# A change to a kernel

A Trainium2 kernel in raw Bass. Each change is traced through the code before it is run; then its result is given, and at the end why.

## The inputs

From the reference program:

~~~python
D_MODEL = 1024
BATCH = 1
SEQ = 256
DEPTH = 2
CHUNK = 64
N_MIXERS = 4
N_A = len(range(0, DEPTH, N_MIXERS))
N_B = len(range(1, DEPTH, N_MIXERS))
N_C = len(range(2, DEPTH, N_MIXERS))
N_D = len(range(3, DEPTH, N_MIXERS))
EPS = 1e-6
Q_BLOCK = 128
MLA_HEADS = 16
MLA_NOPE = 64
MLA_ROPE = 32
MLA_QK = MLA_NOPE + MLA_ROPE
MLA_V = 64
MLA_Q_RANK = 384
MLA_KV_RANK = 256
ROPE_BASE = 10000.0
ML_HEADS = 4
ML_QK = D_MODEL // 8
ML_V = D_MODEL // 4
GATE_CAP = 15.0
GLA_HEADS = 4
GLA_K = D_MODEL // 8
GLA_V = D_MODEL // 4
GLA_GATE_RANK = 16
GLA_TAU = 16.0
CONV_WIDTH = 31
D_FF = 4 * D_MODEL
N_A_LAYERS = DEPTH // 2
N_B_LAYERS = DEPTH - N_A_LAYERS
D_FF_2 = 2816
CONV_WIDTH_2 = 3
N_HEADS = 16
N_KV_GROUPS = 4
HEADS_PER_GROUP = N_HEADS // N_KV_GROUPS
HEAD_DIM = D_MODEL // N_HEADS
N_BRANCH = 3
CMP_BLOCK = 32
CMP_STRIDE = 16
CMP_HIDDEN = 2 * HEAD_DIM
SLC_BLOCK = 64
N_SELECT = 16
WINDOW = 512
N_BUCKETS = 32
MAX_EXACT = N_BUCKETS // 2
MAX_DISTANCE = 4096
NEG = -1e30
def setup_inputs(seed=0):
    out = dict(first_inputs(seed))
    for name, value in second_inputs(seed + 1).items():
        if name != "x":
            out[name + "_2"] = value
    return out
def setup_inputs(seed=0):
    import zlib
    import numpy as np
    out = dict(_drawn_inputs(seed))
    spreads = {}
    factors = {'norm_mix': 2.83,
     'mla_q_norm': 8.0,
     'mla_kv_norm': 8.0,
     'mla_q_gain': 8.0,
     'mla_k_gain': 8.0,
     'mlstm_head_norm': 6.938,
     'ffn1_norm_2': 8.0,
     'mix_norm_2': 3.63,
     'ffn2_norm_2': 21.486,
     'attn_q_norm_2': 27.336,
     'kv_norm_2': 26.603,
     'k_norm_2': 23.448,
     'cmp_pe_k_2': 106.845,
     'cmp_pe_v_2': 199.555,
     'rel_bias_2': 29.062}
    for name, (base, spread) in spreads.items():
        noise = np.random.default_rng([zlib.crc32(name.encode()), seed]).standard_normal(out[name].shape)
        drawn = base * np.exp(spread * noise) if base else spread * noise
        out[name] = __import__('jax').numpy.asarray(drawn.astype(out[name].dtype))
    for name, factor in factors.items():
        out[name] = (out[name] * factor).astype(out[name].dtype)
    return out
~~~

## The kernel

This version passes the check below. Parts that the changes do not touch are left out, as marked.

~~~python
from contextlib import ExitStack
import numpy as np
import concourse.bass as bass
from concourse import mybir
F32 = mybir.dt.float32
F32R = mybir.dt.float32r
ACT = mybir.ActivationFunctionType
ALU = mybir.AluOpType
AX_X = mybir.AxisListType.X
P = 128
S = 256
TB = S // P
D = 1024
KD = D // P
BLK = 8
TILE = BLK * P
RING = 4
# ... lines 18 to 21 left out
H, NOPE, ROPE, VD = 16, 64, 32, 64
# ... lines 23 to 31 left out
G, HG, DH = 4, 4, 64
# ... lines 33 to 51 left out
for _name, _n in [("mix_0", 8), ("ffn_0", 8), ("mix_1", 8), ("ffn_1", 8), ("pre_0", 8), ("mid_0", 8), ("post_0", 8),
                  ("kvn", 8), ("pre_1", 8), ("mid_1", 8), ("post_1", 8), ("q_norm", KQ), ("kv_norm", KKV),
# ... lines 54 to 92 left out
    for tb in range(TB):
# ... lines 94 to 96 left out
def build(nc, x_in, tiles, vecs, rows, consts, rel_bias, w1c_k, w1c_v, w2c_k, w2c_v, y_out):
    ctx = ExitStack()
    with ctx:
        def sb(name, shape, dt=F32):
            return ctx.enter_context(nc.sbuf_tensor(name, shape, dt))
        def sem(name):
            return ctx.enter_context(nc.semaphore(name))
# ... lines 104 to 118 left out
        eps = sb("eps", [P, 1])
        std = sb("std", [P, 64])
        rstd = sb("rstd", [P, 64])
# ... lines 122 to 127 left out
        bias = sb("bias", [P, H * S])
# ... lines 129 to 137 left out
        def part(at, n):
            return arena[:, at:at + n]
        psum = ctx.enter_context(nc.psum_tensor("psum", [P, 8 * BANK], F32))
        def bank(b, a=0, z=BANK, p=slice(None)):
            return psum[p, b * BANK + a:b * BANK + z]
# ... lines 143 to 146 left out
        STAT, RB = 4, 5
        tile_loaded = [sem(f"tile_loaded{s}") for s in range(RING)]
        hi_ready, lo_ready = sem("hi_ready"), sem("lo_ready")
        tile_done = sem("tile_done")
        out_read = sem("out_read")
        half_ready = sem("half_ready")
        x_loaded, loaded = sem("x_loaded"), sem("loaded")
        n_gates = sem("n_gates")
        const_ready = sem("const_ready")
        ssq_ready = sem("ssq_ready")
        stat_done, std_ready = sem("stat_done"), sem("std_ready")
        sq_ready = sem("sq_ready")
        xhi_ready, xs_ready = sem("xhi_ready"), sem("xs_ready")
        hhi_ready, hs_ready = sem("hhi_ready"), sem("hs_ready")
        sil_ready = sem("sil_ready")
        r_scaled, x_ready = sem("r_scaled"), sem("x_ready")
        dve_step = sem("dve_step")
        stored = sem("stored")
        row_ready = sem("row_ready")
        bias_done, bias_out, bias_in = sem("bias_done"), sem("bias_out"), sem("bias_in")
        head_sq, head_sum, head_std = sem("head_sq"), sem("head_sum"), sem("head_std")
        head_k, a_mask, a_rope = sem("head_k"), sem("a_mask"), sem("a_rope")
        a_keys, pool_step = sem("a_keys"), sem("pool_step")
        a_st, a_turn, a_qkT, a_s, a_max, a_exp = (sem(f"a_{n}") for n in ("st", "turn", "qkT", "s", "max", "exp"))
        a_pT, a_pTs, a_pv, a_o = (sem(f"a_{n}") for n in ("pT", "pTs", "pv", "o"))
        o_turn = {n: sem(f"turn_{n}") for n in ("o_a", "o_m", "o_n")}
        m_gates, m_tanh, m_rows, m_at, m_cols, m_floor, m_bcd, m_st, m_logw, m_exp, m_ptd = (
            sem(f"m_{n}") for n in ("gates", "tanh", "rows", "at", "cols", "floor", "bcd", "st", "logw", "exp", "ptd"))
        m_one_, m_num, m_hd, m_sqd, m_stdd, m_gated = (sem(f"m_{n}") for n in ("one", "num", "hd", "sqd", "stdd", "gated"))
# ... lines 176 to 183 stand in the diff
        half0, hid0, sil0, n_half, n_hid, n_sil = {}, {}, {}, 0, 0, 0
        SCALED = ["down_0", "down_1", "out_0", "out_1", "out_2", "out_3"]
        for name, _, outs in STAGES:
            half0[name], hid0[name], sil0[name] = n_half, n_hid, n_sil
            kind = name.split("_")[0]
            if kind == "up" or name in SCALED:
                n_half += outs
            n_hid += {"up": outs, "glu": outs // 2, "cin": outs // 3}.get(kind, 0)
            n_sil += {"glu": outs // 2}.get(kind, 0)
        RES = [n for n, _, _ in STAGES if n.split("_")[0] in ("wo", "down", "out", "cout")]
# ... lines 194 to 252 left out
        m_o = part(4128, TB * D)
# ... lines 254 to 258 left out
        m_h = part(9856, TB * D)
# ... lines 260 to 272 left out
                                         *(part(c_at + 3840 + 64 * j, G * NC) for j in (2, 3, 4)))
        nq_tok = part(0, TB * D)
        no_tok = part(2048, TB * D)
        n_gate = part(4096, TB * 3 * H)
        n_sq = part(4224, TB * 512)
        n_r = part(6272, TB * H)
        n_ss = part(6304, TB * H)
# ... lines 280 to 286 stand in the diff
        n_mn, n_ri, n_sc = ([part(13504 + 16 * j + 4 * w, 4) for w in range(4)] for j in range(3))
        n_cl = [part(13568 + H * NC * tb, H * NC) for tb in range(TB)]
        n_cmx, n_crs, n_csc = (part(14048 + TB * H * j, TB * H) for j in range(3))
        n_cpT = arena[0:G * NC, 14144:14144 + 2 * S]
        NORMS = ["mix_0", "cq", "ffn_0", "mix_1", "ffn_1", "pre_0", "mid_0", "post_0", "kvn", "mid_1", "post_1"]
        NEXT = dict(zip(RES, NORMS[2:]))
        TO_ROWS = [n for n in NORMS if n not in ("cq", "mid_1")]
        TO_COLUMNS = ["mix_0", "cq", "mix_1", "kvn", "mid_1"]
        SUMS = [n for n in NORMS if n != "cq"]
        STAT0 = {n: j + 1 for j, n in enumerate(NORMS)}
        SSQ0 = {n: (KD + 1) * j for j, n in enumerate(SUMS)}
        STD0, n_std = {}, 0
        for name in NORMS:
            n_std += (name in TO_ROWS) + (name in TO_COLUMNS) + (name == "cq")
            STD0[name] = n_std
        XS0, n_xs = {}, 0
        for name in ["mix_0", "cq", "o_a", "ffn_0", "mix_1", "o_m", "ffn_1", "pre_0", "mid_0", "post_0", "kvn", "pre_1", "mid_1",
# ... lines 304 to 338 left out
        def _(pool):
            pool.memset(ones[:, :], 1.0).then_inc(const_ready, 1)
            pool.memset(eps[:, :], EPS).then_inc(const_ready, 1)
# ... lines 342 to 347 left out
            def stage(h, first):
                def cols(t, size):
                    return t.rearrange("p (t c) -> p t c", t=TB)[:, :, h * size:(h + 2) * size].rearrange("p t (h d) -> p t h d", h=2)
                def then(ins):
                    then.n += 1
                    ins.then_inc(pool_step, 1)
                    pool.wait_ge(pool_step, then.n)
                then.n = first
                qs, ks = (t[h // 2 % 2].rearrange("p (t h d) -> p t h d", t=TB, h=2) for t in (q_st, k_st))
                rk = cols(rstd[:, 2 * H:4 * H], 1)
# ... lines 358 to 380 left out
            for h in range(H):
                both = n_sum2[h % 2].rearrange("p (t d) -> p t d", t=TB)
                br = n_br[h % 4].rearrange("p (t b d) -> p t b d", t=TB, b=2)
                pool.wait_ge(n_od, h + 1)
                pool.tensor_tensor(both, br[:, :, 0, :], br[:, :, 1, :], ALU.add).then_inc(n_added, 1)
                pool.wait_ge(n_co, 1 + h // 8)
# ... lines 387 to 389 left out
        def _(act):
            def split(t, q=0):
                if isinstance(q, int) and t + RING * q >= N_TILES:
                    return
                s = t % RING
                act.wait_ge(tile_loaded[s], (q + (t // RING + 1)) * 16)
                if t >= RING:
                    act.wait_ge(tile_done, q * RING + (t + 1 - RING))
                act.activation(w_hi[s][:, :], raw[s][:, :], ACT.Copy).then_inc(hi_ready, 1)
            def root(name):
                act.wait_ge(stat_done, STAT0[name])
                if name in TO_ROWS:
                    act.activation(stdb[:, :], bank(RB, 0, S), ACT.Sqrt, bias=eps[:, 0:1], scale=1.0 / D).then_inc(std_ready, 1)
                if name in TO_COLUMNS:
                    for col, size in [(4, Q_RANK), (6, KV_RANK)] if name == "cq" else [(0, D)]:
                        act.activation(std[:, col:col + TB], bank(STAT, col, col + TB), ACT.Sqrt, bias=eps[:, 0:1],
                                       scale=1.0 / size).then_inc(std_ready, 1)
            def split_x(dst, src, gain):
                act.activation(dst, src, ACT.Copy, scale=gain).then_inc(xhi_ready, 1)
            def used(name, tiles_, first=0):
                for t in range(TILE0[name] + first, TILE0[name] + tiles_):
                    split(t + RING)
            def residual_one(name):
                t0, o0, gain = TILE0[name], OUT0[name], VEC[NEXT[name]]
                act.preload_act_table(ACT.Sqrt)
                with act.Fori(0, KD // 4) as i:
                    for u in range(4):
# ... lines 417 to 420 left out
                        split(t0 + u + RING, i)
            def residual(name, per, outs=KD):
# ... lines 423 to 426 left out
                def four(i):
                    for u in range(4):
                        b = (o0 + u) % 4
                        for j in range(per - 1):
                            split(t0 + u * per + j + RING, i * per)
# ... lines 432 to 434 left out
                        split(t0 + u * per + per - 1 + RING, i * per)
# ... lines 436 to 442 left out
                else:
                    act.preload_act_table(ACT.Sqrt)
                    with act.Fori(0, outs // 4) as i:
                        four(i)
            def up(name):
                t0, o0 = TILE0[name], OUT0[name]
                with act.Fori(0, FF1 // 4) as i:
                    for u in range(4):
# ... lines 451 to 454 left out
                        split(t0 + u + RING, i)
                        act.wait_ge(out_read, i * 4 + (o0 + u + 1))
                        act.activation(at(hs, i * (8 * S) + u * 2 * S, S), fsum[b][:, :], ACT.Copy).then_inc(hhi_ready, 1)
            def glu(name, between=None):
                t0, o0 = TILE0[name], OUT0[name]
                between = between or {}
                def four(i):
                    for u in range(4):
                        split(t0 + u + RING, i)
# ... lines 464 to 477 left out
            def conv():
                name = "cin"
                t0, o0 = TILE0[name], OUT0[name]
                with act.Fori(0, KD // 4) as i:
                    for u in range(12):
                        split(t0 + u + RING, i * 3)
# ... lines 484 to 487 left out
            def mla():
                root("mix_0")
# ... lines 490 to 497 left out
                root("cq")
# ... lines 499 to 505 left out
                split(tq)
# ... lines 507 to 509 left out
                split(tq + 1)
                act.wait_ge(head_k, 1)
                act.activation(std[:, 2 * H:4 * H], ss[:, 2 * H:4 * H], ACT.Sqrt, bias=eps[:, 0:1], scale=1.0 / QK).then_inc(head_std, 1)
                split(tq + 2)
# ... lines 514 to 516 left out
                split(tq + 3)
                split(tq + 4)
# ... lines 519 to 521 left out
                split(tv)
                split(tv + 1)
# ... lines 524 to 526 left out
                def exps(i, u):
                    act.wait_ge(a_max, i * 4 + (u + 1))
                    for tb, (a, z) in enumerate([(0, P), (P, 3 * P)]):
                        act.activation(prob[u % 2][:, a:z], bank(score_bank[u % 2], a, z), ACT.Exp, scale=at(rstd, i * 4 + (tb * H + u), 1),
                                       bias=nmx[u][:, tb:tb + 1], accum_out=rsum[u][:, tb:tb + 1]).then_inc(a_exp, 1)
# ... lines 532 to 539 left out
                act.activation(std[:, 0:2 * H], ss[:, 0:2 * H], ACT.Sqrt, bias=eps[:, 0:1], scale=1.0 / QK).then_inc(head_std, 1)
# ... lines 541 to 547 left out
            def out_hi(name, chunks=range(KD), gain=None):
                for k in chunks:
                    act.wait_ge(o_turn[name], k + 1)
                    act.activation(hi_part(os_, k), bank(5 + k % 3, 0, S), ACT.Copy,
                                   scale=1.0 if gain is None else vec[:, gain + k:gain + k + 1]).then_inc(xhi_ready, 1)
            def mlstm():
                root("mix_1")
# ... lines 555 to 557 left out
                act.activation(m_ti, m_ti, ACT.Tanh, scale=1.0 / GATE_CAP).then_inc(m_tanh, 1)
                act.activation(m_tf, m_tf, ACT.Tanh, scale=1.0 / GATE_CAP).then_inc(m_tanh, 1)
                act.wait_ge(m_tanh, 2)
                act.activation(m_nb, m_tf, ACT.Exp, scale=-GATE_CAP).then_inc(m_tanh, 1)
                act.wait_ge(m_tanh, 3)
                act.activation(m_tf, m_nb, ACT.Ln, bias=ones[0:MH, 0:1]).then_inc(m_tanh, 1)
                used("mqk", 8, 2)
                def floors():
                    act.wait_ge(m_cols, 1)
                    act.activation(m_col[:, TB * MH:], m_col[:, TB * MH:], ACT.Exp).then_inc(m_floor, 1)
                def exps(h):
                    act.wait_ge(m_logw, h + 1)
                    act.activation(m_w[h], m_w[h], ACT.Exp).then_inc(m_exp, 1)
                def squares(h):
                    act.wait_ge(m_hd, h + 1)
                    for tb in range(TB):
# ... lines 574 to 576 left out
                        act.activation(m_sq, m_h[:, tb * D + h * MV:tb * D + (h + 1) * MV], ACT.Square,
# ... lines 578 to 580 left out
                def gates(g):
                    for tb in range(TB):
                        o = OUT0["mo"] + 2 * g + tb
                        act.wait_ge(tile_done, TILE0["mo"] + 4 * g + 4)
                        act.wait_ge(out_read, o)
                        act.activation(m_o[:, tb * D + g * 512:tb * D + (g + 1) * 512], bank(o % 4), ACT.Sigmoid,
                                       scale=rstd[:, tb:tb + 1]).then_inc(out_read, 1)
                def roots():
                    act.wait_ge(m_sqd, TB * MH)
                    act.activation(m_sr, m_ss, ACT.Sqrt, bias=eps[:, 0:1], scale=1.0 / MV).then_inc(m_stdd, 1)
                between = {("mv", 2): [floors, lambda: exps(0)], ("mv", 3): [lambda: exps(1)], ("mv", 4): [lambda: exps(2)],
                           ("mv", 5): [lambda: exps(3)], ("mo", 1): [lambda: squares(0)],
                           ("mo", 2): [lambda: squares(1), lambda: squares(2)], ("mo", 3): [lambda: squares(3), roots],
                           ("mo", 4): [lambda: gates(0)], ("mo", 5): [lambda: out_hi("o_m", range(3), VEC["head_norm"])],
                           ("mo", 6): [lambda: out_hi("o_m", [3], VEC["head_norm"])]}
                for name in ("mv", "mo"):
                    for j in range(8):
                        if (name, j) == ("mo", 7):
                            gates(1)
                        split(TILE0[name] + j + RING)
# ... lines 601 to 603 left out
            def nsa_kv():
                root("kvn")
# ... lines 606 to 616 left out
            def key_roots():
                act.wait_ge(c_sum, 2)
                act.activation(std[:, 8:8 + 16], c_ss, ACT.Sqrt, bias=eps[:, 0:1], scale=1.0 / DH).then_inc(c_std, 1)
            def compressed_hidden():
                act.wait_ge(c_bias, 1)
                for j in range(2):
                    act.activation(c_hid[j], bank(4, j * P, j * P + G * NC), ACT.Gelu_apprx_tanh, bias=c_pe[:, j:j + 1]).then_inc(c_gelu, 1)
            def compressed_squares():
                act.wait_ge(c_kc, 1)
                act.activation(c_kcsq, bank(6, 0, G * NC), ACT.Square).then_inc(c_kcsqd, 1)
            def compressed_roots():
                act.wait_ge(c_kcss, 1)
# ... lines 629 to 648 stand in the diff
                        act.wait_ge(n_sum, 2)
# ... lines 650 to 660 stand in the diff
                        act.activation(n_qTa[:, (2 * g + b) * 512:(2 * g + b + 1) * 512], bank(4 + b), ACT.Copy).then_inc(n_qTd, 1)
                def compressed_exps(g):
                    act.wait_ge(n_clog, g + 1)
                    for tb, c in enumerate((NC0, NC)):
                        cl = n_cl[tb].rearrange("p (h c) -> p h c", h=H)[:, 8 * g:8 * g + 8, 0:c]
                        act.activation(cl, cl, ACT.Exp, scale=-1.0).then_inc(n_cexp, 1)
                def compressed_turned(g):
                    act.wait_ge(n_cT, g + 1)
                    for tb in range(TB):
                        act.activation(n_cpT[:, tb * S:(tb + 1) * S], bank(4 + tb, 0, S, slice(0, G * NC)), ACT.Copy).then_inc(n_cTs, 1)
                def exps(k, e):
# ... lines 672 to 675 left out
                    for tb, (a, z) in enumerate([(0, P), (P, 3 * P)]):
                        for br in range(2):
                            m = 2 * tb + br
                            ins = act.activation(n_p[e][:, br * 384 + a:br * 384 + z], n_l[e][:, br * 384 + a:br * 384 + z], ACT.Exp,
                                                 scale=-1.0, bias=n_mn[h % 4][:, m:m + 1])
                    ins.then_inc(n_exp, 1)
                def probs_turned(k, e):
                    h = 2 * k + e
                    if k:
                        act.wait_ge(n_pv, h - 1)
                    for br in range(2):
# ... lines 687 to 713 stand in the diff
            act.wait_ge(const_ready, 3)
            for k in range(KD):
                split_x(hi_part(xs, k), x[:, k * S:(k + 1) * S], vec[:, VEC["mix_0"] + k:VEC["mix_0"] + k + 1])
                if k == KD // 2:
                    split(1)
            split(2)
            for k in range(KD):
                if k == KD // 2:
                    split(3)
# ... lines 723 to 727 left out
            root("ffn_0")
# ... lines 729 to 732 left out
            root("ffn_1")
            up("up_1")
            residual("down_1", 4)
            root("pre_0")
            glu("glu_0")
            residual("out_0", FF2_TILES)
            root("mid_0")
            conv()
            residual_one("cout")
            root("post_0")
# ... lines 743 to 749 left out
            for g in range(P // COPIES):
                act.dma_start(bias[g * COPIES:(g + 1) * COPIES, :].rearrange("p (h s) -> p h s", h=H),
# ... lines 752 to 755 left out
            root("post_1")
# ... lines 757 to 759 left out
        def _(dve):
            steps = Steps()
            def then(ins):
                dve.wait_ge(dve_step, steps.mark(ins))
# ... lines 764 to 772 left out
                dve.tensor_tensor(w_lo[s][:, :], raw[s][:, :], hi_of(w_hi[s][:, :]), ALU.subtract).then_inc(lo_ready, 1)
            def clear_sums(name):
                dve.memset(ssq[:, :], 0.0).then_inc(ssq_ready, 1)
            def norm(name):
                dve.wait_ge(std_ready, STD0[name])
                if name in TO_ROWS:
                    then(dve.reciprocal(rb[:, :], stdb[:, :]))
                if name in ("ffn_0", "ffn_1", "mid_0"):
# ... lines 781 to 790 stand in the diff
                    clear_sums(SUMS[SUMS.index(name) + 1])
            def rest_x(dst, src, gain, hi, count):
                dve.wait_ge(xhi_ready, count)
                dve.scalar_tensor_tensor(out=dst, in0=src, scalar=gain, in1=hi_of(hi), op0=ALU.mult, op1=ALU.subtract).then_inc(xs_ready, 1)
            def rest_all(name, dst):
                for k in range(KD):
                    g = VEC[name] + k
                    rest_x(lo_part(dst, k), x[:, k * S:(k + 1) * S], vec[:, g:g + 1], hi_part(dst, k), XS0[name] + k + 1)
# ... lines 799 to 808 left out
            def token_major(name, outs, dst, tiles_, col=0):
                for o in range(outs):
# ... lines 811 to 817 left out
                    dve.tensor_scalar(d, src, rstd[:, col + o % 2:col + o % 2 + 1], None, ALU.mult).then_inc(out_read, 1)
# ... lines 819 to 940 left out
            def mla():
# ... lines 942 to 960 left out
                def up_kv(name, dst, g):
                    for tb in range(TB):
# ... lines 963 to 966 left out
                        dve.tensor_scalar(dst[:, tb * n + g * 512:tb * n + (g + 1) * 512], bank((OUT0[name] + 2 * g + tb) % 4),
                                          rstd[:, col:col + 1], None, ALU.mult).then_inc(out_read, 1)
                dve.wait_ge(a_rope, 1)
                for tb in range(TB):
                    ins = dve.tensor_scalar(kr_tok[:, tb * ROPE:(tb + 1) * ROPE], bank(7, tb * ROPE, (tb + 1) * ROPE), rstd[:, tb:tb + 1],
# ... lines 972 to 987 left out
                dve.reciprocal(rstd[:, 2 * H:4 * H], std[:, 2 * H:4 * H]).then_inc(a_keys, 1)
# ... lines 989 to 997 left out
                then(dve.reciprocal(rstd[:, 0:2 * H], std[:, 0:2 * H]))
                then(dve.tensor_scalar(rstd[:, 0:2 * H], rstd[:, 0:2 * H], QK ** -0.5, None, ALU.mult))
                def maxima(i, u):
# ... lines 1001 to 1005 left out
                    r = rstd[:, 0:2 * H].rearrange("p (t h) -> p t h", t=TB)
# ... lines 1007 to 1009 left out
                def outputs(i, u):
                    dve.wait_ge(a_exp, i * 8 + 2 * (u + 1))
                    then(dve.reciprocal(rinv[u], rsum[u]))
# ... lines 1013 to 1030 left out
            def mlstm():
# ... lines 1032 to 1065 left out
                def values(g):
                    v4 = m_v.rearrange("p (t h c) -> p t h c", t=TB, h=MH)
                    for tb in range(TB):
                        dve.wait_ge(tile_done, TILE0["mv"] + 4 * g + 4)
                        dve.tensor_scalar(v4[:, tb, 2 * g:2 * g + 2, 0:MV], bank((OUT0["mv"] + 2 * g + tb) % 4).rearrange("p (h c) -> p h c", h=2),
                                          rstd[:, tb:tb + 1], None, ALU.mult).then_inc(out_read, 1)
                def head(h):
# ... lines 1073 to 1081 left out
                    then(dve.reciprocal(m_dn[h], m_dn[h]))
                    for tb in range(TB):
                        ins = dve.tensor_scalar(m_h[:, tb * D + h * MV:tb * D + (h + 1) * MV], bank(b + tb, 0, MV), m_dn[h][:, tb:tb + 1],
                                                None, ALU.mult)
                    ins.then_inc(m_hd, 1)
                def gate(g):
                    for tb in range(TB):
                        dve.wait_ge(out_read, OUT0["mo"] + 2 * g + tb + 1)
                        for h in (2 * g, 2 * g + 1):
                            out = m_h[:, tb * D + h * MV:tb * D + (h + 1) * MV]
                            ins = dve.scalar_tensor_tensor(out=out, in0=out, scalar=m_r[:, tb * MH + h:tb * MH + h + 1],
                                                           in1=m_o[:, tb * D + h * MV:tb * D + (h + 1) * MV], op0=ALU.mult, op1=ALU.mult)
# ... lines 1094 to 1108 left out
                then(dve.reciprocal(m_r, m_sr))
# ... lines 1110 to 1132 left out
            def keys():
                dve.wait_ge(c_std, 1)
                then(dve.reciprocal(c_r, std[:, 8:8 + 16]))
# ... lines 1136 to 1153 left out
            def compressed():
                dve.wait_ge(c_kcstdd, 1)
                then(dve.reciprocal(c_kcr, c_kcstd))
# ... lines 1157 to 1170 left out
            def nsa():
                gate4 = n_gate.rearrange("p (t h b) -> p t h b", t=TB, b=3)
                b4 = bias[:, :].rearrange("p (h a b) -> p h a b", h=H, b=CSTRIDE)
# ... lines 1174 to 1176 left out
                def gates():
                    dve.wait_ge(n_gates, 1)
                    then(dve.tensor_scalar(n_gate, n_gate, 1.0, None, ALU.add))
                    then(dve.reciprocal(n_gate, n_gate))
                def evacuate(g):
                    for tb in range(TB):
                        dve.wait_ge(tile_done, TILE0["nq"] + 4 * g + 4)
                        dve.tensor_scalar(nq_tok[:, tb * D + g * 512:tb * D + (g + 1) * 512], bank((OUT0["nq"] + 2 * g + tb) % 4),
                                          n_nr8[:, tb:tb + 1], None, ALU.mult).then_inc(out_read, 1)
                def query_sums(g):
                    for tb in range(TB):
                        dve.wait_ge(n_sqd, 2 * g + tb + 1)
# ... lines 1189 to 1195 stand in the diff
                        dve.tensor_tensor(q, q, r.unsqueeze(2).to_broadcast([P, 8, DH]), ALU.mult).then_inc(n_scaled, 1)
                def compressed_logits(g):
                    dve.wait_ge(n_cs, g + 1)
                    views = [(cl3[tb][:, 8 * g:8 * g + 8, 0:c], c, first) for tb, (c, first) in enumerate(((NC0, 9), (NC, 1)))]
                    for tb, (cl, c, first) in enumerate(views):
                        raw_ = bank(6, tb * P, (tb + 1) * P).rearrange("p (j x) -> p j x", j=4)[:, :, 0:2 * NC]
                        ins = dve.tensor_tensor(cl.rearrange("p (j e) c -> p j e c", e=2),
                                                raw_.rearrange("p j (e c) -> p j e c", e=2)[:, :, :, 0:c],
# ... lines 1204 to 1211 left out
                    ins.then_inc(n_clog, 1)
                def compressed_scales(g):
                    dve.wait_ge(n_cexp, 2 * g + 2)
                    mine = slice(8 * g, 8 * g + 8)
                    for tb, c in enumerate((NC0, NC)):
                        ins = dve.tensor_reduce(crs3[:, tb, mine], cl3[tb][:, mine, 0:c], AX_X, ALU.add)
                    then(ins)
                    then(dve.reciprocal(crs3[:, :, mine], crs3[:, :, mine]))
                    then(dve.tensor_tensor(csc3[:, :, mine], crs3[:, :, mine], gate4[:, :, mine, 0], ALU.mult))
                    valid = const("valid", 0, TB).unsqueeze(2).to_broadcast([P, TB, 8])
                    then(dve.tensor_tensor(csc3[:, :, mine], csc3[:, :, mine], valid, ALU.mult))
                def compressed_outputs(g):
                    dve.wait_ge(n_cpv, g + 1)
                    for tb in range(TB):
                        ins = dve.tensor_tensor(no4[:, tb, 8 * g:8 * g + 8], bank(6 + tb).rearrange("p (h d) -> p h d", d=DH),
                                                csc3[:, tb, 8 * g:8 * g + 8].unsqueeze(2).to_broadcast([P, 8, DH]), ALU.mult)
                    ins.then_inc(n_co, 1)
                def logits(k, e):
# ... lines 1230 to 1233 left out
                    for tb, (a, z) in enumerate([(0, P), (P, 3 * P)]):
                        table = bias[:, h * S + (P if tb == 0 else 0):(h + 1) * S]
                        for br in range(2):
                            m = 2 * tb + br
                            ins = dve.tensor_tensor_reduce(out=n_l[e][:, br * 384 + a:br * 384 + z], in0=bank(2 * e + br, a, z), in1=table,
                                                           scale=1.0, scalar=3.0e38, op0=ALU.add, op1=ALU.min,
                                                           accum_out=n_mn[h % 4][:, m:m + 1])
                    ins.then_inc(n_log, 1)
                def outputs(k, e):
                    h = 2 * k + e
                    dve.wait_ge(n_pv, h + 1)
                    pv = bank(6 + e, 0, 4 * (DH + 1)).rearrange("p (n c) -> p n c", c=DH + 1)
                    ri, sc = n_ri[h % 4], n_sc[h % 4]
                    then(dve.reciprocal(ri.unsqueeze(2), pv[:, :, DH:]))
                    then(dve.tensor_tensor(sc.rearrange("p (t b) -> p t b", b=2), ri.rearrange("p (t b) -> p t b", b=2),
                                           gate4[:, :, h, 1:3], ALU.mult))
                    if h >= 4:
                        dve.wait_ge(n_added, h - 3)
# ... lines 1252 to 1283 stand in the diff
            clear_sums("mix_0")
            for k in range(KD):
                dve.wait_ge(sq_ready, k + 1)
                dve.wait_ge(ssq_ready, k + 1)
                dve.tensor_tensor(ssq[:, :], ssq[:, :], ASQ[:, k * S:(k + 1) * S], ALU.add).then_inc(ssq_ready, 1)
            dve.wait_ge(loaded, 16 * 3)
            dve.wait_ge(const_ready, 3)
            norm("mix_0")
# ... lines 1292 to 1315 left out
            norm("mid_1")
# ... lines 1317 to 1322 left out
        def _(pe):
# ... lines 1324 to 1335 left out
            def sums(name):
                if name == "cq":
                    pe.wait_ge(sq_ready, SQ0["cq"] + 1)
                    for tb in range(TB):
                        for k in range(KQ + KKV):
                            col, first, last = (4, 0, KQ - 1) if k < KQ else (6, KQ, KQ + KKV - 1)
                            ins = pe.matmul(bank(STAT, col + tb, col + tb + 1), ASQ[:, k * S + tb * P:k * S + (tb + 1) * P], ones[:, 0:1],
                                            start=k == first, stop=k == last)
                else:
# ... lines 1345 to 1349 left out
                    if name in TO_COLUMNS:
                        for tb in range(TB):
                            ins = pe.matmul(bank(STAT, tb, tb + 1), ssq[:, tb * P:(tb + 1) * P], ones[:, 0:1], start=True, stop=True)
                ins.then_inc(stat_done, 1)
# ... lines 1354 to 1456 left out
            def turn_outputs(name, src, ready, chunks=range(KD)):
                pe.wait_ge(*ready)
                for k in chunks:
                    if k >= 3:
                        pe.wait_ge(xs_ready, XS0[name] + k - 2)
                    for tb in range(TB):
                        ins = pe.transpose(bank(5 + k % 3, tb * P, (tb + 1) * P), src[:, tb * D + k * P:tb * D + (k + 1) * P], ident)
                    ins.then_inc(o_turn[name], 1)
            def mla():
# ... lines 1466 to 1474 left out
                def turn(i, u):
# ... lines 1476 to 1509 left out
                turn(0, 0)
                turn(0, 1)
# ... lines 1512 to 1514 left out
                turn(0, 2)
                scores(0, 1)
                turn_probs(0, 0)
                heads_loop(pe, lambda i, u: ahead(turn, i, u, 3), lambda i, u: ahead(scores, i, u, 2), values,
# ... lines 1519 to 1587 left out
            def nsa():
                def turn_queries(g):
                    pe.wait_ge(n_scaled, 2 * g + 2)
                    if g:
                        pe.wait_ge(n_pTd, 4)
                    for j in range(4):
                        for tb in range(TB):
                            col = j % 2 * S + tb * P
                            ins = pe.transpose(bank(4 + j // 2, col, col + P), nq_tok[:, tb * D + (4 * g + j) * P:][:, 0:P], ident)
                    ins.then_inc(n_turn, 1)
# ... lines 1598 to 1604 stand in the diff
                            ins = pe.matmul(bank(6, tb * P + j * 32, tb * P + j * 32 + 2 * NC), n_qTa[:, at_:at_ + P],
                                            kcT[:, j % 2 * 2 * NC:(j % 2 + 1) * 2 * NC], start=True, stop=True)
                    ins.then_inc(n_cs, 1)
# ... lines 1608 to 1615 stand in the diff
                            ins = pe.transpose(bank(4 + tb, j * P, (j + 1) * P, slice(0, G * NC)), n_cl[tb][:, cols:cols + G * NC], ident)
# ... lines 1617 to 1624 stand in the diff
                                            start=True, stop=True)
                    ins.then_inc(n_cpv, 1)
                def scores(k):
                    pe.wait_ge(n_qTd, 2 if k < 4 else 4)
                    if k:
                        pe.wait_ge(n_log, 2 * k)
                    for br in range(2):
                        for q0, q1, k1, at_ in ((0, P, P, 0), (P, S, S, P)):
                            for e in range(2):
                                rows = slice(e * DH, (e + 1) * DH)
                                key0 = (br * 2 + k % 2) * S
                                ins = pe.matmul(bank(2 * e + br, at_, at_ + k1), n_qTa[rows, k * S + q0:k * S + q1],
                                                kT[rows, key0:key0 + k1], start=True, stop=True)
                    ins.then_inc(n_s, 1)
                def turn_probs(k, e):
                    h = 2 * k + e
                    pe.wait_ge(n_exp, h + 1)
# ... lines 1642 to 1653 stand in the diff
                        ins.then_inc(n_pT, 1)
                def values(k, e):
                    h, w = 2 * k + e, (2 * k + e) % G
# ... lines 1657 to 1665 stand in the diff
                            for n, (block, sb_) in enumerate(blocks):
                                ins = pe.matmul(bank(6 + e, at_, at_ + DH + 1), n_pTs[e][:, br * 384 + block * P:br * 384 + (block + 1) * P],
                                                vtok3[:, (sb_ * 2 + br) * G + w, :], start=n == 0, stop=n == len(blocks) - 1)
                    ins.then_inc(n_pv, 1)
                feature("ngate", 1, "mid_1", norm_="mid_1")
# ... lines 1671 to 1695 stand in the diff
            def after(event, first):
                return lambda c: (event, first + c + 1)
            mla()
            residual_one("wo_a", os_, after(xs_ready, XS0["o_a"]), turn_others("o_a", o_tok, (a_o, H)))
            feature("up_0", FF1, "ffn_0", norm_="ffn_0")
            residual("down_0", FF1 // BLK, FF1, hs, after(hs_ready, hid0["up_0"]))
            mlstm()
# ... lines 1703 to 1738 left out
_OUT = ((D, S), "float32")
def kernel(**inputs):
# ... lines 1741 to 1748 left out
    kv = a["w_kv_2"].reshape(D, 3, 2, G, DH)
# ... lines 1750 to 1756 left out
    stream = [
# ... lines 1758 to 1764 left out
        glu[0], out[0], feature_tiles(interleave(w_cin[:, D:2 * D], w_cin[:, 2 * D:], w_cin[:, :D])),
        feature_tiles(a["conv_w_out_2"][0]), glu[1], out[1],
        token_tiles(kv[:, 1:, :, :, :].transpose(0, 2, 1, 3, 4).reshape(D, -1)),
        feature_tiles(np.stack([kv[:, 0], kv[:, 0]], axis=3).reshape(D, -1)), glu[2], out[2],
        narrow_tile(wq[:, H * DH:].reshape(D, H, 3)[:, heads].reshape(D, -1)),
        token_tiles(wq[:, :H * DH].reshape(D, H, DH)[:, heads].reshape(D, -1)),
        feature_tiles(a["attn_w_o_2"][0].reshape(H, DH, D)[heads].reshape(D, D)), glu[3], out[3],
# ... lines 1772 to 1778 left out
    for name, v in (("mix_0", a["norm_mix"][0]), ("ffn_0", a["norm_ffn"][0]), ("mix_1", a["norm_mix"][1]), ("ffn_1", a["norm_ffn"][1]),
                    ("pre_0", a["ffn1_norm_2"][0]), ("mid_0", a["mix_norm_2"][0]), ("post_0", a["ffn2_norm_2"][0]),
                    ("kvn", a["kv_norm_2"]), ("pre_1", a["ffn1_norm_2"][1]), ("mid_1", a["mix_norm_2"][1]),
# ... lines 1782 to 1800 left out
~~~

## The check

Each version is built for the chip and then run in the instruction-level simulator with its race detector on. The run must end, and the outputs must be finite and agree with the reference within bounds. A version can fail by a data race, a semaphore race, a deadlock, NaN or inf, wrong values, a read of memory that it has not written, or a refusal by the build. The simulator fills memory that was never written with NaN and refuses most reads of bytes that still belong to an earlier tile. The race detector takes semaphore waits and drains, with what follows from them, as order. Queue order serves between TensorE's matmuls and transposes, except in the row-tile case below; on another engine it does not order a compute instruction's write after an earlier compute instruction's read, whatever the distance. It also counts as data races, when nothing orders them, two engines on one PSUM bank and 32-partition quadrant, reads included; two matmuls from different row tiles of one tiling mode into one bank and quadrant; and two Pool instructions in which different Q7 cores both read or both write the same 16 partitions, the cores being counted from each operand's start partition. A wait on an engine's compute instruction covers its earlier compute instructions. Most reads of SBUF or PSUM bytes last written under another tensor's name are refused, padding included.

## Change 1, to the kernel above

~~~diff
--- before.py
+++ after.py
@@ -176,8 +176,8 @@
         c_loaded, c_sqd, c_sum, c_std, c_bias, c_gelu, c_kc, c_kcsqd, c_kcss, c_kcstdd = (
             sem(f"c_{n}") for n in ("loaded", "sqd", "sum", "std", "bias", "gelu", "kc", "kcsqd", "kcss", "kcstdd"))
         c_kn, c_kt, c_kT, c_hd, c_vcd, c_end = (sem(f"c_{n}") for n in ("kn", "kt", "kT", "hd", "vcd", "end"))
-        n_gturn, n_sqd, n_sum, n_lnd, n_root, n_scaled, n_turn, n_qTd, n_cs, n_clog, n_cexp, n_cT, n_cTs, n_cpv, n_co = (
-            sem(f"n_{n}") for n in ("gturn", "sqd", "sum", "lnd", "root", "scaled", "turn", "qTd", "cs", "clog", "cexp", "cT", "cTs",
+        n_gturn, n_sqd, n_sum, n_std_, n_root, n_scaled, n_turn, n_qTd, n_cs, n_clog, n_cexp, n_cT, n_cTs, n_cpv, n_co = (
+            sem(f"n_{n}") for n in ("gturn", "sqd", "sum", "std", "root", "scaled", "turn", "qTd", "cs", "clog", "cexp", "cT", "cTs",
                                     "cpv", "co"))
         n_s, n_log, n_exp, n_pT, n_pTd, n_pv, n_od, n_added, n_oo = (
             sem(f"n_{n}") for n in ("s", "log", "exp", "pT", "pTd", "pv", "od", "added", "oo"))
@@ -280,7 +280,7 @@
         n_qTa = part(6336, 2 * D)
         n_br = [part(14720 + S * j, S) for j in range(4)]
         n_sum2 = [part(15744 + P * j, P) for j in range(2)]
-        n_nr, n_nr8, n_ln = (part(16000 + 32 * j, 32) for j in range(3))
+        n_nr, n_nr8 = (part(16000 + 32 * j, TB) for j in range(2))
         n_l = [part(8896 + 768 * j, 768) for j in range(2)]
         n_p = [part(10432 + 768 * j, 768) for j in range(2)]
         n_pTs = [part(11968 + 768 * j, 768) for j in range(2)]
@@ -629,20 +629,17 @@
                 act.activation(c_kcstd, bank(5, 64, 64 + G * NC), ACT.Sqrt, bias=eps[:, 0:1], scale=1.0 / DH).then_inc(c_kcstdd, 1)
             def nsa():
                 t0 = TILE0["nq"]
-                act.wait_ge(stat_done, STAT0["mid_1"])
-                act.activation(n_ln[:, 0:TB], bank(STAT, 0, TB), ACT.Ln, bias=eps[:, 0:1], scale=1.0 / D).then_inc(n_lnd, 1)
-                act.wait_ge(n_lnd, 1)
-                act.activation(rstd[:, 0:TB], n_ln[:, 0:TB], ACT.Exp, scale=-0.5).then_inc(std_ready, 1)
+                root("mid_1")
                 used("ngate", 1)
-                split(t0 + RING)
-                act.wait_ge(n_gturn, 1)
-                act.wait_ge(n_root, 1)
-                for tb in range(TB):
-                    ins = act.activation(n_gate[:, tb * 3 * H:(tb + 1) * 3 * H], bank(7, tb * 3 * H, (tb + 1) * 3 * H), ACT.Exp,
-                                         scale=n_nr[:, tb:tb + 1])
-                ins.then_inc(n_gates, 1)
-                for t in range(t0 + 1, t0 + 4):
+                for t in range(t0, t0 + 4):
                     split(t + RING)
+                def gates():
+                    act.wait_ge(n_gturn, 1)
+                    act.wait_ge(n_root, 1)
+                    for tb in range(TB):
+                        ins = act.activation(n_gate[:, tb * 3 * H:(tb + 1) * 3 * H], bank(7, tb * 3 * H, (tb + 1) * 3 * H), ACT.Exp,
+                                             scale=n_nr[:, tb:tb + 1])
+                    ins.then_inc(n_gates, 1)
                 def squares(g):
                     act.wait_ge(out_read, OUT0["nq"] + 2 * g + 2)
                     if g:
@@ -650,11 +647,9 @@
                     for tb in range(TB):
                         act.activation(n_sq[:, tb * 512:(tb + 1) * 512], nq_tok[:, tb * D + g * 512:tb * D + (g + 1) * 512],
                                        ACT.Square).then_inc(n_sqd, 1)
-                def inverse_roots(g):
+                def roots(g):
                     act.wait_ge(n_sum, 2 * g + 2)
-                    act.activation(n_ln[:, 0:16], n_ss[:, 16 * g:16 * g + 16], ACT.Ln, bias=eps[:, 0:1]).then_inc(n_lnd, 1)
-                    act.wait_ge(n_lnd, g + 2)
-                    act.activation(n_r[:, 16 * g:16 * g + 16], n_ln[:, 0:16], ACT.Exp, scale=-0.5).then_inc(n_root, 1)
+                    act.activation(std[:, 32 + 16 * g:32 + 16 * g + 16], n_ss[:, 16 * g:16 * g + 16], ACT.Sqrt, bias=eps[:, 0:1])                       .then_inc(n_std_, 1)
                 def queries_turned(g):
                     act.wait_ge(n_turn, g + 1)
                     for b in range(2):
@@ -687,27 +682,26 @@
                         act.wait_ge(n_pT, 2 * h + br + 1)
                         act.activation(n_pTs[e][:, br * 384:(br + 1) * 384], bank(4 + br, 0, 384), ACT.Copy).then_inc(n_pTd, 1)
                 squares(0)
-                inverse_roots(0)
+                roots(0)
                 split(t0 + 4 + RING)
                 queries_turned(0)
-                split(t0 + 5 + RING)
-                compressed_exps(0)
-                split(t0 + 6 + RING)
-                split(t0 + 7 + RING)
-                compressed_turned(0)
+                for t in range(t0 + 5, t0 + 8):
+                    split(t + RING)
                 squares(1)
-                inverse_roots(1)
+                roots(1)
                 for k in range(H // 2):
                     exps(k, 0)
+                    if k == 0:
+                        gates()
                     exps(k, 1)
-                    if k == 2:
-                        compressed_exps(1)
+                    if k in (0, 4):
+                        compressed_exps(k // 4)
                     probs_turned(k, 0)
                     probs_turned(k, 1)
                     if k == 0:
                         queries_turned(1)
-                    if k == 2:
-                        compressed_turned(1)
+                    if k in (1, 4):
+                        compressed_turned(k // 4)
                 out_hi("o_n")
             split(0)
             act.wait_ge(x_loaded, 16 * 2)
@@ -781,10 +775,7 @@
                     then(dve.tensor_tensor(rs[:, :], rb[:, :], rb[:, :], ALU.mult))
                 if name in ("pre_0", "post_0", "kvn", "post_1"):
                     then(dve.tensor_scalar(rs[:, :], rb[:, :], 0.5, None, ALU.mult))
-                if name == "mid_1":
-                    dve.tensor_scalar(n_nr8[:, 0:TB], rstd[:, 0:TB], -DH ** -0.5, None, ALU.mult)
-                    dve.tensor_scalar(n_nr[:, 0:TB], rstd[:, 0:TB], -1.0, None, ALU.mult).then_inc(n_root, 1)
-                elif name in TO_COLUMNS:
+                if name in TO_COLUMNS:
                     col, n = (4, 2 * TB) if name == "cq" else (0, TB)
                     then(dve.reciprocal(rstd[:, col:col + n], std[:, col:col + n]))
                 if name in SUMS and name != SUMS[-1]:
@@ -1189,7 +1180,8 @@
                         dve.tensor_reduce(n_ss[:, 16 * g + 8 * tb:16 * g + 8 * tb + 8],
                                           n_sq[:, tb * 512:(tb + 1) * 512].rearrange("p (n d) -> p n d", d=DH), AX_X, ALU.add).then_inc(n_sum, 1)
                 def query_scales(g):
-                    dve.wait_ge(n_root, g + 2)
+                    dve.wait_ge(n_std_, g + 1)
+                    then(dve.reciprocal(n_r[:, 16 * g:16 * g + 16], std[:, 32 + 16 * g:32 + 16 * g + 16]))
                     for tb in range(TB):
                         q = nq_tok[:, tb * D + g * 512:tb * D + (g + 1) * 512].rearrange("p (n d) -> p n d", d=DH)
                         r = n_r[:, 16 * g + 8 * tb:16 * g + 8 * tb + 8]
@@ -1252,32 +1244,32 @@
                     dve.tensor_tensor(n_br[h % 4].rearrange("p (n d) -> p n d", d=DH), pv[:, :, 0:DH],
                                       sc.unsqueeze(2).to_broadcast([P, 4, DH]), ALU.mult).then_inc(n_od, 1)
                 narrow("ngate", 3 * H)
+                dve.tensor_scalar(n_nr, rstd[:, 0:TB], -1.0, None, ALU.mult).then_inc(n_root, 1)
+                then(dve.tensor_scalar(n_nr8, rstd[:, 0:TB], -DH ** -0.5, None, ALU.mult))
                 dve.memset(n_cl[0], 0.0)
-                gates()
                 evacuate(0)
                 query_sums(0)
                 query_scales(0)
                 dve.wait_ge(bias_in, 16 * (P // COPIES))
                 compressed_logits(0)
-                compressed_scales(0)
                 evacuate(1)
                 query_sums(1)
-                compressed_outputs(0)
                 logits(0, 0)
                 logits(0, 1)
                 query_scales(1)
+                gates()
                 for k in range(H // 2):
                     if k + 1 < H // 2:
                         logits(k + 1, 0)
                         logits(k + 1, 1)
+                    if k in (2, 5):
+                        compressed_outputs(k // 4)
                     outputs(k, 0)
                     outputs(k, 1)
-                    if k == 1:
+                    if k == 3:
                         compressed_logits(1)
-                    if k == 2:
-                        compressed_scales(1)
-                    if k == 3:
-                        compressed_outputs(1)
+                    if k in (1, 4):
+                        compressed_scales(k // 4)
                 out_lo("o_n")
             dve.wait_ge(x_loaded, 16 * 2)
             rest_all("mix_0", xs)
@@ -1598,7 +1590,8 @@
                 def compressed_scores(g):
                     pe.wait_ge(n_qTd, 2 * g + 2)
                     if g:
-                        pe.wait_ge(n_od, 3)
+                        pe.wait_ge(n_co, 1)
+                        pe.wait_ge(n_od, 7)
                     for j in range(4):
                         for tb in range(TB):
                             at_ = (4 * g + j) * S + tb * P
@@ -1608,8 +1601,7 @@
                 def compressed_turn(g):
                     pe.wait_ge(n_cexp, 2 * g + 2)
                     pe.wait_ge(n_qTd, 2 * g + 2)
-                    if g:
-                        pe.wait_ge(n_pTd, 12)
+                    pe.wait_ge(n_pTd, 20 if g else 8)
                     for tb in range(TB):
                         for j in range(2):
                             cols = (2 * g + j) * G * NC
@@ -1617,8 +1609,7 @@
                     ins.then_inc(n_cT, 1)
                 def compressed_values(g):
                     pe.wait_ge(n_cTs, 2 * g + 2)
-                    if g:
-                        pe.wait_ge(n_od, 8)
+                    pe.wait_ge(n_od, 10 if g else 4)
                     for tb in range(TB):
                         for j in range(2):
                             ins = pe.matmul(bank(6 + tb, j * S, (j + 1) * S), n_cpT[:, tb * S + j * P:tb * S + (j + 1) * P], vc[:, :],
@@ -1642,12 +1633,10 @@
                     for br in range(2):
                         if h:
                             pe.wait_ge(n_pTd, 2 * h + br - 1)
-                        else:
-                            pe.wait_ge(n_cTs, 2)
                         if h == 2:
                             pe.wait_ge(n_qTd, 4)
-                        if h == 6:
-                            pe.wait_ge(n_cTs, 4)
+                        if h in (4, 10):
+                            pe.wait_ge(n_cTs, 2 if h == 4 else 4)
                         for n in range(3):
                             col = br * 384 + n * P
                             ins = pe.transpose(bank(4 + br, n * P, (n + 1) * P), n_p[e][:, col:col + P], ident)
@@ -1657,9 +1646,12 @@
                     pe.wait_ge(n_pTd, 2 * h + 2)
                     if k:
                         pe.wait_ge(n_od, h - 1)
-                    if h == 4:
+                    if h == 1:
+                        pe.wait_ge(n_gates, 1)
+                    if h == 8:
                         pe.wait_ge(n_clog, 2)
-                    pe.wait_ge(n_co, 1 if k < 4 else 2)
+                    if k in (2, 5):
+                        pe.wait_ge(n_co, 1 + k // 4)
                     for tb, blocks in enumerate((((0, 0),), ((1, 0), (2, 1)))):
                         for br in range(2):
                             at_ = (2 * tb + br) * (DH + 1)
@@ -1671,25 +1663,23 @@
                 pe.wait_ge(c_end, 2)
                 token_major("nq", 2, KD, between={3: lambda: turn_narrow("ngate", 3 * H).then_inc(n_gturn, 1),
                                                   12: lambda: turn_queries(0), 14: lambda: compressed_scores(0)})
-                compressed_turn(0)
                 pe.wait_ge(out_read, OUT0["nq"] + 4)
                 scores(0)
-                compressed_values(0)
                 for k in range(H // 2):
                     turn_probs(k, 0)
                     if k + 1 < H // 2:
                         scores(k + 1)
                     turn_probs(k, 1)
+                    if k in (2, 5):
+                        compressed_values(k // 4)
                     values(k, 0)
                     values(k, 1)
                     if k == 0:
                         turn_queries(1)
-                    if k == 1:
+                    if k in (1, 4):
+                        compressed_turn(k // 4)
+                    if k == 3:
                         compressed_scores(1)
-                    if k == 2:
-                        compressed_turn(1)
-                    if k == 3:
-                        compressed_values(1)
                 turn_outputs("o_n", no_tok, (n_oo, H), range(3))
             def turn_others(name, src, ready):
                 return {c: lambda c=c: turn_outputs(name, src, ready, [c + 3]) for c in range(KD - 3)}
~~~

### Trace

**Step 1. The diff, hunk by hunk.**
- Semaphores: `n_lnd` becomes `n_std_` (named "n_std").
- Arena: `n_ln` goes; `n_nr`, `n_nr8` are TB columns at 16000 and 16032.
- ACT: `root("mid_1")` replaces Ln/Exp, four splits come first, and `gates()` is a function that reads bank 7.
- ACT: `roots(g)` writes `std[:, 32+16g:48+16g]`.
- ACT order: gates after exps(0,0), compressed_exps at k=0,4, compressed_turned at k=1,4.
- DVE norm: mid_1 takes the ordinary reciprocal.
- DVE: `query_scales` forms `n_r`; `n_nr`/`n_nr8` follow narrow; gates, compressed scales, logits and outputs move.
- PE: new thresholds on `n_co`, `n_od`, `n_pTd`, `n_cTs`, `n_gates`, `n_clog`; compressed turn at k=1,4, values at k=2,5, scores(1) at k=3.

**Step 2. Names and std_ready.** Python's `n_std` is a counter, so `n_std_` does not collide. `STD0` adds one for mid_1 (in TO_COLUMNS, not TO_ROWS), and `root` increments once for it. The DVE reciprocal writes `rstd[:,0:2]` under `then`. Earlier ACT readers of rstd precede the ACT Sqrt whose `std_ready` DVE awaits.

**Step 3. n_nr, n_nr8.** Both read rstd after the `then` in norm. ACT gates waits `n_root` 1, now incremented by the `n_nr` write, its only increment. `evacuate` reads `n_nr8` after its `then`. The bytes lie inside the old span.

**Step 4. std columns and n_r.** std has 64 columns; g=1 ends at 64. Columns 32..63 were last MLA's key roots, and key roots use 8..23. `n_r` was written by ACT after `n_sum`; DVE now writes it after `n_std_` g+1, an ACT instruction at that same place, so it inherits that order. `then` covers the reciprocal before the multiply. Does the in-place scaling overtake ACT squares? `n_std_` is on a later ACT instruction and covers them. Values: 1/sqrt(ss+eps) equals exp(-0.5 ln(ss+eps)), and no 1/DH is needed because `n_nr8` carries DH**-0.5.

**Step 5. memset of n_cl[0].** The removed gates() held waits after this memset. Can compressed_logits(0) collide with it? `then(dve.reciprocal(n_r...))` in query_scales(0) waits on a later DVE instruction, which covers the memset.

**Step 6. Start of the stage.** The four splits need at most tile_done t0+4, meaning PE chunks 0..7; the turn_narrow at chunk 3 needs DVE narrow, not ACT gates. Tiles through t0+7 are then split, so PE reaches chunk 12. turn_queries(0) needs `n_scaled` 2, through query_sums(0), roots(0) and query_scales(0): all reachable. split(t0+8) needs tile_done t0+5, reached before chunk 12. queries_turned(0) gives `n_qTd` 2 for compressed_scores(0), then the last three splits follow. DVE passes compressed_logits(0) and evacuate(1); ACT squares(1) waits on that and `n_sum` 2, and roots(1) follows. No cycle.

**Step 7. k=0.** DVE does logits(0,0), logits(0,1), query_scales(1) (`n_std_` 2 is already ahead in ACT), then gates() on `n_gates`. ACT does exps(0,0) on the first logits, then gates, so the wait is met. Bank 7: ACT gates reads it and PE later writes values(0,1); `if h == 1: pe.wait_ge(n_gates, 1)` orders the two, and so does `n_exp` 2 in turn_probs(0,1), since exps(0,1) follows gates on ACT. Bank 6: values(0,0) overwrites what compressed_logits(0) read; its wait `n_pTd` 2 leads through ACT and `n_exp` to `n_log`, a DVE increment after those reads. The lost `n_cTs` 2 at h=0 matters for banks 4/5 only if an earlier compressed turn existed; their last reader is queries_turned(0), covered by `n_qTd` 2. turn_queries(1) waits `n_scaled` 4 and `n_pTd` 4, both produced before ACT's queries_turned(1).

**Step 8. k=1.** turn_probs h=2 waits `n_qTd` 4. compressed_turn(0) waits `n_cexp` 2 (ACT at k=0) and `n_pTd` 8, the eight reads of h=0..3. Its own `n_qTd` 2 looks too low beside queries_turned(1), yet the same PE queue already waited for 4 at h=2. ACT reads banks 4/5 in compressed_turned(0) after probs_turned(1,1). PE turn_probs h=4 waits `n_cTs` 2. DVE compressed_scales(0) has gates and `n_cexp` behind it.

**Step 9. k=2.** DVE does logits(3), compressed_outputs(0), outputs(2). PE does turn_probs(2,0), scores(3), turn_probs(2,1), compressed_values(0). The last waits `n_od` 4, given by outputs(1,1) at k=1, so banks 6 and 7 are free. values(2,0) waits `n_co` 1, after the last compressed read. Pool holds at `n_co` 1 already at h=0, with `n_added` at 1. Does DVE need more first? outputs needs n_added only at h=4, after compressed_outputs(0). It closes.

**Step 10. k=3, k=4.** compressed_scores(1) writes bank 6; its last reader, outputs h=6, gives `n_od` 7. DVE then reads it in compressed_logits(1), and values h=8 waits `n_clog` 2. DVE reaches that without h=8: outputs(3,1) needs `n_pv` 8, queued earlier on PE. ACT compressed_exps(1) waits `n_clog` 2, then serves probs h=8,9. compressed_turn(1) waits `n_pTd` 20 = ten heads; h=10 waits `n_cTs` 4. The rewrite of `n_cpT` follows `n_cT` 2, which covers PE's earlier compressed_values(0) reads.

**Step 11. k=5 and the tail.** compressed_values(1) waits `n_od` 10, outputs(4,1) at k=4; values(5,0) waits `n_co` 1+5//4=2. Pool stops at h=8 with `n_added` 9; outputs(4,*) needs 5 and 6, and compressed_outputs(1) precedes h=10. k=6,7 use only head waits. turn_outputs still waits `n_oo` 16.

**Step 12. Left-out lines.** The bodies of ACT exps (672-675), DVE logits (1230-1233) and Pool 387-389 are unseen. Their loop order, logits(k+1) before outputs(k), is unchanged, but their exact waits cannot be read.

**Step 13. Weighing.** No moved read precedes its write, and the four-queue order advances for every k. The riskiest access is the late ACT read of bank 7 against values(0,1), closed by `n_gates` at h==1; next is Pool's early stop on `n_co`, closed by compressed_outputs standing before outputs at k=2 and k=5. The forecast is that the version will pass.

Verdict before the run: it passes the check (chance of passing: 88 in 100).

### Result

The version passed the check. It also gave the right result on a Trainium2 chip.

## Why change 1 passed

A near version deadlocked:

~~~text
DeadlockException: Deadlock detected!
simulate(): machine quiescent with 26 timeline(s) still parked — deadlock:
  Core 0: PL waits for DVE, DVE waits for PL.
  The program has branches, so an instruction said to be still to come may never run.
  Core 0: PL is stuck at I-328 (EventSemaphore, just before kernel.py:388): n_co (Sem198) is 0 and must be >= 1. DVE I-6758 (TensorTensor, kernel.py:1218) would add 1, but
~~~

From that version to this one:

~~~diff
--- before.py
+++ after.py
@@ -1263,4 +1263,6 @@
                         logits(k + 1, 0)
                         logits(k + 1, 1)
+                    if k in (2, 5):
+                        compressed_outputs(k // 4)
                     outputs(k, 0)
                     outputs(k, 1)
@@ -1269,6 +1271,4 @@
                     if k in (1, 4):
                         compressed_scales(k // 4)
-                    if k in (2, 5):
-                        compressed_outputs(k // 4)
                 out_lo("o_n")
             dve.wait_ge(x_loaded, 16 * 2)
@@ -1610,5 +1610,5 @@
                 def compressed_values(g):
                     pe.wait_ge(n_cTs, 2 * g + 2)
-                    pe.wait_ge(n_od, 12 if g else 6)
+                    pe.wait_ge(n_od, 10 if g else 4)
                     for tb in range(TB):
                         for j in range(2):
@@ -1651,6 +1651,6 @@
                     if h == 8:
                         pe.wait_ge(n_clog, 2)
-                    if k in (3, 6):
-                        pe.wait_ge(n_co, k // 3)
+                    if k in (2, 5):
+                        pe.wait_ge(n_co, 1 + k // 4)
                     for tb, blocks in enumerate((((0, 0),), ((1, 0), (2, 1)))):
                         for br in range(2):
@@ -1671,4 +1671,6 @@
                         scores(k + 1)
                     turn_probs(k, 1)
+                    if k in (2, 5):
+                        compressed_values(k // 4)
                     values(k, 0)
                     values(k, 1)
@@ -1677,6 +1679,4 @@
                     if k in (1, 4):
                         compressed_turn(k // 4)
-                    if k in (2, 5):
-                        compressed_values(k // 4)
                     if k == 3:
                         compressed_scores(1)
~~~

The easiest place to break is the loop between Pool and DVE. At h = 0 Pool adds once, so `n_added` is 1, and then stops at `pool.wait_ge(n_co, 1 + h // 8)`, needing `n_co` 1. On DVE, `if h >= 4: dve.wait_ge(n_added, h - 3)` asks for 1 at h = 4, which is met, and for 2 at h = 5, which Pool can give only after `n_co` 1.

The passing version issues `compressed_outputs(k // 4)` at k = 2 before `outputs(2, 0)` and `outputs(2, 1)`. On PE, `compressed_values(0)` stands before `values(2, 0)` and waits for `n_od` 4, which `outputs(1, 1)` supplies. `n_co` therefore reaches 1 before the h = 5 wait.

In the near version `compressed_outputs(0)` came after both outputs, and `compressed_values(0)` wanted `n_od` 6, which needs h = 5 itself. The message shows Pool stuck with `n_co` 0 and DVE I-6758, which would add 1, still to come. The DVE wait is not named; likely it is `n_added` 2 at h = 5.

The rule comes from the code: an in-order queue must not hold an increment behind a wait that depends on it. The value waits at k = 2 and 5 moved with it, so banks 6 and 7 are not overwritten before `n_co` 1 and 2.

The trace in hindsight. Step 9 decided it: it asked whether DVE needs more from Pool before `n_co` 1 and found `compressed_outputs(0)` ahead of the outputs.

One statement there is false: "outputs needs n_added only at h=4". The code has `if h >= 4`, with `h - 3`: 1 at h = 4, already given, and 2 at h = 5, the wait that would block. The conclusion stands, since both follow `compressed_outputs(0)`.

Step 13 ranked the bank 7 read first; the near run shows the Pool wait was the tighter place.

Step 12 left the waits in ACT `exps`, DVE `logits` and the rest of the Pool loop open, and step 6 leaned on the unprinted `token_major` body. The pass settles that these raise no fault in the check, and the chip run gave the right result.

To carry over. When a block that signals another engine moves inside a software-pipelined loop, compute for each head the count that the other engine can reach before that signal, and compare it with every wait standing ahead of the block, here `n_added` 2 at h = 5 against Pool stopped at 1.
